# A change to a kernel

A Trainium2 kernel in raw Bass. Each change is traced through the code before it is run; then its result is given, and at the end why.

## The inputs

From the reference program:

~~~python
D_MODEL = 1024
BATCH = 1
SEQ = 256
DEPTH = 2
N_MEM = 256
BLOCK = 128
ROPE_THETA = 10000.0
EPS = 1e-6
NEG = -1e30
MAX_POS_OFFSET = 1024
A_HEADS = 8
A_KV_HEADS = 2
A_GROUP = A_HEADS // A_KV_HEADS
A_HD = 64
A_WINDOW = 128
B_HEADS = 8
B_Q_LORA = 384
B_KV_LORA = 256
B_NOPE = 64
B_ROPE = 32
B_V = 64
C_PATTERNS = ((128, 1), (512, 4), (2048, 16))
N_C_GROUPS = len(C_PATTERNS)
C_HEADS = 8
C_HD = 64
M_HEADS = 4
M_HD = 128
N_BRANCH = 4
BRANCH_W = 512
D_FF = 4 * D_MODEL
IN_SIZES = ((A_HEADS * A_HD, A_KV_HEADS * A_HD, A_KV_HEADS * A_HD, B_Q_LORA, B_KV_LORA, B_ROPE)
            + (C_HEADS * C_HD,) * (3 * N_C_GROUPS)
            + (M_HEADS * M_HD, N_BRANCH * D_MODEL))
N_IN = sum(IN_SIZES)
IN_SPLITS = tuple(int(s) for s in np.cumsum(IN_SIZES)[:-1])
kernel_name = 'hybrid_gated_swa_mla_dilated_mem_block'
_drawn_inputs = setup_inputs
def setup_inputs(seed: int = 0) -> dict:
    key = jax.random.key(seed)
    ks = jax.random.split(key, 32)
    f32 = jnp.float32
    L = DEPTH
    D = D_MODEL
    def nrm(k, shape, scale):
        return jax.random.normal(k, shape, f32) * scale
    def gain(k, shape):
        return 1.0 + 0.1 * jax.random.normal(k, shape, f32)
    x = nrm(ks[0], (BATCH, SEQ, D), 1.0)
    mem = nrm(ks[1], (BATCH, N_MEM, D), 1.0)
    offsets = jax.random.randint(ks[2], (BATCH, 1), 0, MAX_POS_OFFSET, dtype=jnp.int32)
    positions = (offsets + jnp.arange(SEQ, dtype=jnp.int32)[None, :]).astype(jnp.int32)
    return {
        'x': x,
        'mem': mem,
        'positions': positions,
        'g_mix': gain(ks[3], (L, D)),
        'w_in': nrm(ks[4], (L, D, N_IN), D ** -0.5),
        'b_gate': nrm(ks[5], (L, N_BRANCH * D), 0.1),
        'a_qn': gain(ks[6], (L, A_HD)),
        'a_kn': gain(ks[7], (L, A_HD)),
        'a_sink': nrm(ks[8], (L, A_HEADS), 0.5),
        'b_qa_norm': gain(ks[9], (L, B_Q_LORA)),
        'b_kva_norm': gain(ks[10], (L, B_KV_LORA)),
        'b_w_uq': nrm(ks[11], (L, B_Q_LORA, B_HEADS * (B_NOPE + B_ROPE)), B_Q_LORA ** -0.5),
        'b_w_ukv': nrm(ks[12], (L, B_KV_LORA, B_HEADS * (B_NOPE + B_V)), B_KV_LORA ** -0.5),
        'b_qn': gain(ks[13], (L, B_NOPE + B_ROPE)),
        'b_kn': gain(ks[14], (L, B_NOPE + B_ROPE)),
        'c_qn': gain(ks[15], (L, N_C_GROUPS, C_HD)),
        'c_kn': gain(ks[16], (L, N_C_GROUPS, C_HD)),
        'm_g_mem': gain(ks[17], (L, D)),
        'm_w_kv': nrm(ks[18], (L, D, 2 * M_HEADS * M_HD), D ** -0.5),
        'm_qn': gain(ks[19], (L, M_HD)),
        'm_kn': gain(ks[20], (L, M_HD)),
        'w_branch': nrm(ks[21], (L, N_BRANCH, BRANCH_W, D), BRANCH_W ** -0.5),
        'w_out': nrm(ks[22], (L, D, D), D ** -0.5),
        'g_mlp': gain(ks[23], (L, D)),
        'w_up': nrm(ks[24], (L, D, D_FF), D ** -0.5),
        'w_down': nrm(ks[25], (L, D_FF, D), D_FF ** -0.5),
    }
def setup_inputs(seed=0):
    import zlib
    import numpy as np
    out = dict(_drawn_inputs(seed))
    spreads = {}
    factors = {'b_gate': 4.575,
     'a_qn': 4.505,
     'a_kn': 4.406,
     'a_sink': 45.464,
     'b_qa_norm': 4.429,
     'b_qn': 4.456,
     'b_kn': 4.724,
     'c_qn': 4.92,
     'c_kn': 4.946,
     'm_g_mem': 5.206,
     'm_qn': 7.822,
     'm_kn': 8.0}
    for name, (base, spread) in spreads.items():
        noise = np.random.default_rng([zlib.crc32(name.encode()), seed]).standard_normal(out[name].shape)
        drawn = base * np.exp(spread * noise) if base else spread * noise
        out[name] = jnp.asarray(drawn.astype(out[name].dtype))
    for name, factor in factors.items():
        out[name] = (out[name] * factor).astype(out[name].dtype)
    return out
~~~

## The kernel

This version passes the check below. Parts that the changes do not touch are left out, as marked.

~~~python
from contextlib import ExitStack
import numpy as np
import concourse.bass as bass
from concourse import mybir
P = 128
F32 = mybir.dt.float32
F32R = mybir.dt.float32r
BF16 = mybir.dt.bfloat16
I32 = mybir.dt.int32
ALU = mybir.AluOpType
ACT = mybir.ActivationFunctionType
AX_X = mybir.AxisListType.X
D, S, DEPTH = 1024, 256, 2
TT = S // P
DC = D // P
HD, HR = 64, 32
A_H, A_KV = 8, 2
B_H, B_Q, B_C, B_R = 8, 384, 256, 32
B_W = HD + B_R
C_G, C_H = 3, 8
M_H, M_D = 4, 128
BW, FF = 512, 4 * D
DILATION = (1, 4, 16)
EPS, NEG, THETA = 1e-6, -1e30, 10000.0
COL = {"aq": 0, "akv": 512, "cq": 768, "ckv": 1152, "c": 1440, "mq": 1440 + 9 * 512, "gate": 1440 + 10 * 512}
N_IN = COL["gate"] + 4 * D
assert S == 2 * P and DILATION[0] == 1 and all(d % TT == 0 and d * P >= S for d in DILATION[1:])
C_BLOCKS = TT + C_G - 1
C_FROM = (0, P // 2, 0, P // 2)
assert len(C_FROM) == C_BLOCKS and S == 2 * P
UC, NW = 2, 512
RAW, RING = 4, 4
BANKS = 4
HEADS = "AMBC"
STATS, STAT_W, TOPS = 4, TT * A_H, 64
P_RING, PT_RING = {"C": 4, "": 4}, {"A": 4, "M": 2, "B": 8, "C": 2}
UPS, UW = FF // NW, 2 * P
GCOL = {"g_mix": 0, "g_mlp": DC, "m_g_mem": 2 * DC, "b_qa_norm": 3 * DC, "b_kva_norm": 3 * DC + 3,
        "m_qn": 3 * DC + 5, "m_kn": 3 * DC + 6, "b_qn": 3 * DC + 7, "b_kn": 3 * DC + 8}
G_COLS = 3 * DC + 9
GROW = {"aq": 0, "ak": HD, "bq": 8 * HD, "kr": 8 * HD + B_R}
GROW.update({"cq%d" % g: (2 + g) * HD for g in range(C_G)})
GROW.update({"ck%d" % g: (2 + C_G + g) * HD for g in range(C_G)})
GROW_W = 8 * HD + 2 * B_R
SCALE = {"A": HD ** -0.5, "B": B_W ** -0.5, "C": HD ** -0.5, "M": M_D ** -0.5}
MASK = {("A", 0): (0, P), ("A", 1): (P, S), ("B", 0): (0, P), ("B", 1): (P + S, S),
        ("C", 0): (P + 2 * S, C_BLOCKS * P), ("C", 1): (P + 2 * S + C_BLOCKS * P, C_BLOCKS * P)}
MASK_W = P + 2 * S + 2 * C_BLOCKS * P
STAT = {"h": ("h", 0), "y": ("r", 0), "lat": ("r", 0), "lat3": ("r", 3), "m": ("r", 0), "r0": ("r", 0), "r1": ("r", 4)}
LOADS = 7
ALL_LOADS = 9 * DEPTH - 1
FREQ = HD // 2 + B_R // 2
class Item:
    def __init__(self, kind, engine, cost, order, needs, a, since=0.0):
        self.since = since
        self.kind, self.engine, self.cost, self.order, self.needs, self.a = kind, engine, cost, order, needs, a
        self.opens, self.closed_by = 0, []
        self.banks, self.uses = [], []
        self.end, self.tail, self.led = None, None, False
    def glue(self, after):
        self.tail, after.led = after, True
        self.needs += [n for n in after.needs if n[0] is not self and n not in self.needs]
LOOK = {"PE": 0.1, "ACT": 0.25, "DVE": 0.25, "POOL": 0.0, "DMA": 0.0}
def arrange(items):
# ... lines 65 to 69 left out
    for it in items:
        missing[it] = len(it.needs)
        for before, _ in it.needs:
# ... lines 73 to 77 left out
    def open_banks(n):
        ready = sorted((0.0 if bank_closer[b] is None else bank_closer[b].end + hop, b) for b in range(BANKS)
                       if bank_closer[b] is None or bank_closer[b].end is not None)
        return ready[:n] if len(ready) >= n else None
    while left:
# ... lines 83 to 100 left out
        (begin, _), ready, it = best
        waiting[it.engine].remove((ready, it))
        end = begin
        for it in (it, it.tail) if it.tail else (it,):
# ... lines 105 to 114 left out
            for after in followers.get(it, ()):
                missing[after] -= 1
                if not missing[after] and not after.led:
# ... lines 118 to 120 left out
                    at = max(at, after.since)
                    waiting[after.engine].append((at, after))
    return placed
def act_cost(n, pointers=0):
    return 0.19 + n / 1200 + 0.09 * pointers
def dve_cost(n):
    return 0.155 + n / 960
def plan():
    items, last_of = [], {}
    units, jobs, steps = [], [], []
    n = {"chunk": 0, "norm": 0, "tok": 0, "step": 0, "tile": 0, "group": 0, "mix": 0, "gate": 0, "table": 0,
         "v": 0, "ready": 0, "pv": 0, "osplit": 0, "rotated": 0, "move": 0, "up": 0, "msplit": 0,
         "ring": 0, "scale": 0}
    axis = [0.0]
    def item(kind, engine, cost, needs, order=None, chain=None, since=0.0, **a):
        it = Item(kind, engine, cost, axis[0] if order is None else order,
                  [b if isinstance(b, tuple) else (b, None) for b in needs if b is not None], a, since)
        chain = kind if chain is None else chain
        if chain:
            if chain in last_of:
                it.needs.append((last_of[chain], None))
            last_of[chain] = it
        items.append(it)
        return it
    def count(what):
        n[what] += 1
        return n[what] - 1
    stat_turn, stat_last, tok_turns, tok_ready_at, tok_ready_of = {}, {}, {}, {}, {}
    plain_turns, plain_last = {}, {}
    unit_chunks = []
    held = {"sq": [], "x": [], "xjobs": (), "early": [], "heads": []}
    class Job:
        pass
    def new_job(w, cn):
        job = Job()
        job.j, job.w, job.cn, job.last, job.taken = len(jobs), w, cn, None, None
        jobs.append(job)
        return job
    def unit(w, row, kn, col, cn, l, stat, chunk, first, last, job=None, up=None, sides=((0, 1),)):
        u = len(units)
        units.append(dict(w=w, l=l, row=row, kn=kn, col=col, cn=cn))
        ahead = axis[0] - 9.0
        load = item("load", "DMA", kn * cn * 512 / 300e3,
                    [unit_chunks[u - RAW]["lo"] if u >= RAW else None], order=ahead, u=u)
        hi = item("hi", "ACT", act_cost(kn * cn), [(load, 1.2 if u < RAW else 2.0), unit_chunks[u - RING]["chunks"][-1] if u >= RING else None],
                  order=ahead, u=u)
        lo = item("lo", "DVE", dve_cost(kn * cn), [hi], order=ahead, u=u)
        own = []
        name, c0 = STAT[stat]
        for i, tts in [(i, tts) for tts in sides for i in range(kn)]:
            c = c0 + chunk + i
            begins, ends = first and i == 0, last and i == kn - 1
            needs = [lo, stat_last[name, c][0]]
            if begins and job is not None and job.j >= 2:
                needs.append(jobs[job.j - 2].taken)
            passes = 3 * len(tts) * (cn / 2400 + 0.0135) if up is None else 3 * cn // P * (S / 2400 + 0.0135)
            it = item("chunk", "PE", passes, needs, u=u, i=i, tts=tts, cn=cn, n=count("chunk"), job=job, up=up,
                      first=begins, last=ends, name=name, c=c, turn=stat_last[name, c][1])
            if begins and up is not None:
                up.opener = it
                it.opens = UW // P
            stat_last[name, c][2].append(it)
            own.append(it)
            axis[0] += it.cost
        unit_chunks.append(dict(load=load, lo=lo, chunks=own))
        (job or up).last = own[-1]
    def again(count_, job):
        for own in unit_chunks[-count_:]:
            for it in list(own["chunks"]):
                a = dict(it.a, n=count("chunk"), tts=(1,))
                other = item("chunk", "PE", it.cost, [own["lo"]], **a)
                stat_last[a["name"], a["c"]][2].append(other)
                own["chunks"].append(other)
                job.last = other
    def pieces(w, rows, col, cn, l, stat, row0=0, chunk0=0, part=None, job=None, fine=False):
        kc = rows // P
        job = new_job(w, cn) if job is None else job
        singles = 2 * UC if fine else 0
        room = UC * NW // cn
        for k in list(range(singles)) + list(range(singles, kc, room)):
            if part is None or part[0] <= k < part[1]:
                kn = 1 if k < singles else min(room, kc - k)
                unit(w, row0 + k * P, kn, col, cn, l, stat, chunk0 + k, k == 0, k + kn == kc, job=job)
        return job
    def norm(job, segs, factor, home=None, **k):
        q, tok = count("norm"), count("tok")
        if home is None:
# ... lines 208 to 216 left out
        job.taken = take
# ... lines 218 to 220 left out
        cost = sum(dve_cost(g["n"] * g["d"] * TT) + 0.25 for g in segs)
# ... lines 222 to 233 left out
        norms.append(dict(pow=pw, use=sc))
# ... lines 235 to 296 left out
    def turns(tok, count_, width, dest, mode="plain", gain=None, l=0, order=None):
        plain_turns[dest] = []
        for c in range(0, count_, 2):
            done, job = tok_ready_of[tok]
            turn(("tok", tok), [done], c, min(2, count_ - c), width, dest, mode, gain, l, order=order, home=homes[tok],
                 ready=tok_ready_at.get(tok), scaled=scaled_at.get(tok))
    def row_norm(source, l, factor, came, tt, **k):
        q = count("norm")
        sqr = item("square", "ACT", act_cost(D) + 0.2, list(came) + held["sq"] + [norms[q - STATS]["pow"] if q >= STATS else None],
                   since=15.0, order=axis[0] + 40.0 if factor == "mlp" else 8.0 if not l and source == "x" else None,
                   q=q, src=source, tt=tt, l=l, **k)
        sm = item("sums", "DVE", 0.5, [sqr], q=q, src=source, tt=tt, factor=factor)
        held["sq"] = [sm]
        pw = item("pow", "POOL", 0.56, [sm], q=q, w=1, src=source, tt=tt, factor=factor)
        norms.append(dict(pow=pw, use=sm))
        eps_at[factor] = sm
        factor_at[factor] = pw
    factor_at = {}
    def copy_values(job, dest, factor, takes, stage=None, after=None):
        v = count("v")
        it = item("copyv", "ACT", 1.3 if factor else 0.6, [job.last, factor_at.get(factor), after], order=axis[0] - 0.0, job=job, dest=dest, factor=factor, v=v, after=after,
                  takes=takes, root=factor_at.get(factor))
        values_at[dest] = it
        if takes:
            job.taken = it
        if stage:
            values_at[dest] = moved[stage] = item("vmove", "ACT", 1.5, [(it, 0.3)], job=job, dest=dest, stage=stage, k=count("move"))
        return it
# ... lines 325 to 353 left out
        each, side = sts[0]["blocks"], 2 if branch in "ABC" else 1
        cost = 0.108 * len(sts) * each + 0.35 if branch in "AC" else 0.216 * len(sts) * each + 0.05
# ... lines 356 to 372 left out
        for st, own in zip(sts, masks_of):
# ... lines 374 to 391 left out
        first, i = sts[0], sts[0]["i"]
        blocks = sum(P - q0 for q0 in C_FROM) / P if branch == "C" else first["blocks"]
        cost = 0.109 * len(sts) * blocks + 0.25 if branch != "M" else 0.218 * blocks
# ... lines 395 to 406 left out
    def split_outs(l, branch, dest, order):
        name, c0 = STAT[dest]
        came = [outs_at[l, branch, tt] for tt in range(TT)]
        readers = [r for c in range(BW // P) for r in stat_last.get((name, c0 + c), (None, None, []))[2]]
        k = count("osplit")
        hi = item("osplit_hi", "ACT", act_cost(BW * TT), came + readers, order=order, branch=branch, c0=c0, name=name, k=k,
                  groups=[on.a["group"]["opener"] for on in came], readers=max((r.a["n"] + 1 for r in readers), default=0))
        lo = item("osplit_lo", "DVE", dve_cost(BW * TT), [hi], order=order, branch=branch, c0=c0, name=name, k=k)
        split_at[branch] = lo
        for c in range(BW // P):
            stat_last[name, c0 + c] = (lo, lo, [])
    def split_mem(c, m, l, came, order):
        name, c0 = STAT["m"]
        readers = [r for i in range(m) for r in stat_last.get((name, c0 + c + i), (None, None, []))[2]]
        k = count("msplit")
        about = dict(c=c, m=m, l=l, k=k, half=c * TT // DC, gain="m_g_mem")
        hi = item("mem_hi", "ACT", m * act_cost(S, 1), [came] + readers, order=order, readers=max((r.a["n"] + 1 for r in readers), default=0),
                  **about)
        lo = item("mem_lo", "DVE", m * dve_cost(S), [hi], order=order, **about)
        for i in range(m):
            stat_last[name, c0 + c + i] = (lo, lo, [])
# ... lines 428 to 431 left out
    def heads_of(l, branch, heads):
        if branch == "A":
            together = [(h, A_H // A_KV + (h ^ 1), h + 1, A_H // A_KV + h) for h in range(0, A_H // A_KV, 2)]
        elif branch in "BC":
            together = [(h, h + 1) for h in range(0, heads, 2)]
        else:
            together = [(h,) for h in range(heads)]
        return [(l, branch, hs, tt, heads) for tt in range(TT) for hs in together]
    def spread(todo, start, end):
        here = axis[0]
        for i, a in enumerate(todo):
            axis[0] = start + (end - start) * i / len(todo)
            head_steps(*a)
        axis[0] = here
# ... lines 446 to 461 left out
    for l in range(DEPTH):
        def x_turns(c0, c1, dest, gain, came, jobs_needed, order=None):
            for c, m in [(c, 1) for c in range(c0, half)] * (not jobs_needed) + [(c, 2) for c in range(max(c0, 0 if jobs_needed else half), c1, 2)]:
                turn(("x", jobs_needed), came if jobs_needed else [(x_loads[min(c // 2, 2)], 1.2)], c, m, P, dest, "split", gain, l,
                     order=order if jobs_needed or c >= half else c - 20.0)
# ... lines 467 to 469 left out
        for tt in range(TT):
            row_norm("x", l, "mix", held["x"], tt, jobs=held["xjobs"])
        for tt in range(TT):
# ... lines 473 to 477 left out
        def w_in(col, cn, part=None, job=None, fine=False):
            return pieces("w_in", D, col, cn, l, "h", part=part, job=job, fine=fine)
# ... lines 480 to 577 left out
        for part in ((0, half), (half, DC)):
# ... lines 579 to 584 left out
        for cg in range(2):
# ... lines 586 to 597 left out
        for tt in range(TT):
            row_norm("x", l, "mlp", came, tt, jobs=tuple(half_jobs))
        axis[0] -= 4.0
        down = [new_job("w_down", BW) for _ in range(2)]
        def down_units(f, cg):
            if l + 1 == DEPTH and f == UPS - 1 and cg:
                for k in range(0, NW // P, UC):
                    unit("w_down", f * NW + k * P, UC, cg * BW, BW, l, "r%d" % (f % 2), k, False, k + UC == NW // P, job=down[cg],
                         sides=((0,),))
                down[cg].sides = [down[cg].last]
                again(2, down[cg])
                return
            for k in range(0, NW // P, UC):
                unit("w_down", f * NW + k * P, UC, cg * BW, BW, l, "r%d" % (f % 2), k, f == 0 and k == 0,
                     f == UPS - 1 and k + UC == NW // P, job=down[cg])
        for f in range(UPS):
            name, c0 = STAT["r%d" % (f % 2)]
            for part in range(NW // UW):
                up = Job()
                for k in range(0, DC, 2 * UC):
                    unit("w_up", k * P, 2 * UC, f * NW + part * UW, UW, l, "h", k, k == 0, k + 2 * UC == DC, up=up)
                cs = range(c0 + part * UW // P, c0 + (part + 1) * UW // P)
                k = count("up")
                about = dict(k=k, up=up, place=2 * (f % 2) + part, cs=cs, name=name)
                rl = item("up_relu", "ACT", UW // P * act_cost(S), [up.last] + ups_hi[k - 4:k - 3] if k >= 4 else [up.last], **about)
# ... lines 623 to 630 left out
                    stat_last[name, c] = (lo, lo, [])
            if f:
                for cg in range(2):
                    down_units(f - 1, cg)
        held["x"], held["xjobs"] = [], ()
        came, half_jobs, root = [], [], factor_at["mlp"]
        for cg in range(2):
            down_units(UPS - 1, cg)
            if l + 1 == DEPTH and cg:
                item("residual", "DVE", 0.7, [down[cg].sides[0], root], job=down[cg], cg=cg, tts=(0, 1), after=down[cg].sides[0], root=root)
                item("residual", "DVE", 0.7, [down[cg].last, root], job=down[cg], cg=cg, tts=(1, 2), after=down[cg].last, root=root)
                continue
            rs = item("residual", "DVE", 1.4, [down[cg].last, root], job=down[cg], cg=cg, order=axis[0] - 3.0, tts=(0, 2), after=down[cg].last,
                      root=root)
            down[cg].taken = rs
            came.append(rs)
            half_jobs.append(down[cg])
            if l + 1 < DEPTH:
                for c in range(cg * half, (cg + 1) * half, 2):
                    turn(("x", tuple(half_jobs)), list(came), c, 2, P, "h", "split", "g_mix", l + 1)
        held["x"], held["xjobs"] = came, tuple(half_jobs)
    placed = arrange(items)
    for k, it in enumerate(e for e in placed["ACT"] if e.kind == "evict" and e.a["mode"] == "split"):
        it.a["hi"] = k
    return units, jobs, placed, n, unit_chunks, homes
def hybrid_block(nc, x, mem, positions, inv_freq, g_mix, w_in, b_gate, a_qn, a_kn, a_sink, b_qa_norm, b_kva_norm,
                 b_w_uq, b_w_ukv, b_qn, b_kn, c_qn, c_kn, m_g_mem, m_w_kv, m_qn, m_kn, w_branch, w_out, g_mlp,
                 w_up, w_down, out):
    units, jobs, placed, count, unit_chunks, homes = plan()
# ... lines 660 to 665 left out
    for it in placed["PE"]:
# ... lines 667 to 672 left out
        if it.kind in ("turn", "scores", "pturn", "gains_turn"):
# ... lines 674 to 680 left out
    for it in placed["ACT"]:
# ... lines 682 to 684 left out
    for it in placed["DVE"]:
# ... lines 686 to 688 left out
    with ExitStack() as ctx:
        def sb(name, shape, dt=F32):
            return ctx.enter_context(nc.sbuf_tensor(name, shape, dt))
        def sem(name):
            return ctx.enter_context(nc.semaphore(name))
        xs = sb("xs", [P, TT, D])
# ... lines 695 to 716 left out
        sums, root = sb("sums", [P, STATS, STAT_W]), sb("root", [P, STATS, STAT_W])
# ... lines 718 to 721 left out
        factor = {n: sb("factor_" + n, [P, TT]) for n in ("mix", "mlp", "mem")}
        den = sb("den", [P, TOPS])
        at = [0]
        def part(n):
            at[0] += n
            return early[:, (at[0] - n) * S:at[0] * S]
# ... lines 728 to 739 left out
        mem_home = nc.dram_tensor("mem_home", [P, DC, S], F32, kind="Internal").ap()
# ... lines 741 to 754 left out
        def home_of(home):
            place = tok[:, home] if home in (0, 1) else (q_c if home[0] == "q" else k_c)[:, int(home[2])].rearrange("p c s -> p (c s)")
            return place.rearrange("p (t c) -> p t c", t=TT)
        lent = PT_RING["B"] - PT_RING["M"]
# ... lines 759 to 767 left out
        sides = {"qC%d" % g: q_c[:, g].rearrange("p c (t i) -> p c t i", t=TT) for g in range(C_G)}
        sides.update({"kC%d" % g: k_c[:, g].rearrange("p c (t i) -> p c t i", t=TT) for g in range(1, C_G)})
        outs = {"A": o_t[:, 0], "B": o_t[:, 1], "M": o_t[:, 2], "C": o_c}
        ps_d = ctx.enter_context(nc.psum_tensor("ps_d", [P, 2, TT, NW], F32))
        ps_b = ctx.enter_context(nc.psum_tensor("ps_b", [P, BANKS, NW], F32))
# ... lines 773 to 775 left out
        set_free = [sem("set_free%d" % i) for i in range(2)]
# ... lines 777 to 780 left out
        means_ready, root_ready = sem("means_ready"), sem("root_ready")
# ... lines 782 to 793 left out
        mem_rounded = sem("mem_rounded")
        gains_landed = sem("gains_landed")
        x_landed, freq_landed = [sem("x_landed%d" % i) for i in range(3)], sem("freq_landed")
        seeded = sem("seeded")
        pool_const, dve_const, ident_ready = sem("pool_const"), sem("dve_const"), sem("ident_ready")
        angle_ready, trig_ready, table_ready = sem("angle_ready"), sem("trig_ready"), sem("table_ready")
        g_first_landed, g_first_turned, g_first_kept = sem("g_first_landed"), sem("g_first_turned"), sem("g_first_kept")
        g_rows_landed = sem("g_rows_landed")
        dve_chain, pool_chain = sem("dve_chain"), sem("pool_chain")
        stored, half_added, part_added = sem("stored"), sem("half_added"), sem("part_added")
        block = ctx.enter_context(nc.Block())
        def set_value(job):
            return job.j // 2 + 1
        def turned(eng, t):
            eng.wait_ge(bank_full[t.banks[0]], t.a["full"][0])
        def emptied(eng, t):
            eng.wait_ge(bank_free[t.banks[0]], t.a["freed"][0])
        def left_by(eng, it):
            if it.kind == "vmove":
                eng.wait_ge(v_moved[it.a["k"] % 2], 16 * 2 * TT * (it.a["k"] // 2 + 1))
            else:
                eng.wait_ge(pv_done, it.a["k"] + 1)
        def up_place(places, a):
            return places.rearrange("p t d -> p (t d)")[:, a["place"] * NW:(a["place"] + 1) * NW].rearrange("p (c s) -> p c s", s=S)
        def unit_in(places, u):
            w = units[u]
            return places[:, u % RING, 0:w["kn"] * w["cn"]].rearrange("p (k n) -> p k n", n=w["cn"])
        def gain_of(a, c, wd=P):
            return g_all[0:wd, a["l"], GCOL[a["gain"]] + c:GCOL[a["gain"]] + c + 1]
        def den_of(st):
            return den[:, st["top"]:st["top"] + 1]
        def top_of(st):
            return neg_top[:, st["top"]:st["top"] + 1]
        def prob_of(st):
            return (prob_c if st["branch"] == "C" else prob)[:, st["slot"]]
        def by_halves(place, g):
            return place.rearrange("p (t g i) -> p g t i", t=TT, g=C_G - 1)[:, g - 1]
        def turned_prob_of(st):
            return turned_probs[st["branch"]][st["pt_slot"]]
        def row_gains(l):
            return [(g_row[:, GROW[n]:GROW[n] + g.shape[-1]], g) for n, g in
                    (("aq", a_qn[l:l + 1, :]), ("ak", a_kn[l:l + 1, :]),
                     ("cq0", c_qn.rearrange("l g d -> l (g d)")[l:l + 1, :]),
                     ("ck0", c_kn.rearrange("l g d -> l (g d)")[l:l + 1, :]),
                     ("bq", b_qn[l:l + 1, HD:B_W]), ("kr", b_kn[l:l + 1, HD:B_W]))] + [(sink[:], a_sink[l:l + 1, :])]
        x_rows = x.rearrange("b (t p) d -> p (b t) d", p=P)
        @block.sync
        def _(sp):
            at_u = {}
            for u, w in enumerate(units):
                if u >= RAW:
                    sp.wait_ge(lo_split, u - RAW + 1)
                l, r0 = w["l"], w["l"] * rows[w["w"]] + w["row"]
                src = flat[w["w"]][r0:r0 + w["kn"] * P, w["col"]:w["col"] + w["cn"]]
                sp.dma_start(unit_in(raw, u), src.rearrange("(k p) n -> p k n", p=P))\
                    .then_inc(raw_landed[u % RAW], 16)
                if u == 5:
                    sp.dma_start(xs[:, :, NW:D], x_rows[:, :, NW:D]).then_inc(x_landed[2], 16)
                if u == 4:
                    sp.dma_start(pos_in.bitcast(I32), positions.rearrange("b (t p) -> p (b t)", p=P),
                                 allow_slow_non_contiguous=True).then_inc(freq_landed, 16)
                    sp.dma_start(inv_in, inv_freq.broadcast_to([P, FREQ])).then_inc(freq_landed, 16)
                if l == 0 and u >= 9 or l and units[u - 1]["l"] < l:
                    at_u[l] = min(at_u.get(l, u), u)
                if l in at_u:
                    if l and u == at_u[l]:
                        sp.wait_ge(gain_table, count["table"] // DEPTH * l)
                    for dst, src in row_gains(l)[2 * (u - at_u[l]):2 * (u - at_u[l]) + 2]:
                        sp.dma_start(dst, src.broadcast_to([P, src.shape[1]]), allow_slow_non_contiguous=True).then_inc(gains_landed, 16)
            to = out.rearrange("b (t p) d -> p (b t) d", p=P)
            first, second = jobs[-2], jobs[-1]
            sp.wait_ge(set_free[first.j % 2], set_value(first))
            sp.dma_start(to[:, :, 0:NW], xs[:, :, 0:NW]).then_inc(stored, 16)
            sp.wait_ge(half_added, 1)
            sp.dma_start(to[:, 0, NW:D], xs[:, 0, NW:D]).then_inc(stored, 16)
            sp.wait_ge(set_free[second.j % 2], set_value(second))
            sp.dma_start(to[:, 1, NW:D], xs[:, 1, NW:D]).then_inc(stored, 16)
            sp.wait_ge(stored, 48)
        @block.gpsimd
        def _(pool):
            nc.gpsimd.memset(no_mask[:], 0.0).then_inc(seeded, 1)
            nc.gpsimd.memset(ident[:], 0.0).then_inc(pool_chain, 1)
            nc.gpsimd.memset(power[:], -0.5)
            nc.gpsimd.memset(inverse[:], -1.0)
            nc.gpsimd.memset(g_rows, 1.0).then_inc(pool_chain, 1)
            pool.wait_ge(pool_chain, 2)
            nc.gpsimd.affine_select(out=ident[:], in_=ident[:], compare_op=ALU.not_equal, fill=1.0, base=0,
# ... lines 881 to 892 left out
            for it in placed["POOL"]:
                a = it.a
                if it.kind == "pow":
# ... lines 896 to 898 left out
                    by = inverse[:] if a["factor"] == "mlp" else power[:, 0:w]
                    nc.gpsimd.tensor_tensor(to, sums[:, slot, 0:w], by, ALU.pow).then_inc(root_ready, 1)
                elif it.kind == "table":
                    i, rw, rope = a["i"], a["rw"], a["rope"]
# ... lines 903 to 939 left out
        def _(act):
            act.dma_start(xs[:, :, 0:2 * P], x_rows[:, :, 0:2 * P]).then_inc(x_landed[0], 16)
            act.dma_start(g_first, g_mix[0].rearrange("(c p) -> c p", p=P)).then_inc(g_first_landed, 16)
            act.dma_start(xs[:, :, 2 * P:NW], x_rows[:, :, 2 * P:NW]).then_inc(x_landed[1], 16)
            act.wait_ge(seeded, 1)
            nc.scalar.activation(nothing[:], no_mask[:], ACT.Sin)
            gained = False
            for it in placed["ACT"]:
                a = it.a
                if it.kind == "keep_first":
                    act.wait_ge(g_first_turned, 1)
                    nc.scalar.activation(g_all[:, 0, 0:DC], ps_d[:, 1, 1, 0:DC], ACT.Copy).then_inc(g_first_kept, 1)
                elif it.kind == "gains_kept":
                    t = a["of"]
# ... lines 954 to 957 left out
                elif it.kind == "hi":
                    u = a["u"]
                    act.wait_ge(raw_landed[u % RAW], 16 * (u // RAW + 1))
                    if u >= RING:
                        act.wait_ge(unit_done, unit_chunks[u - RING]["chunks"][-1].a["n"] + 1)
                    nc.scalar.activation(unit_in(w_hi, u), unit_in(raw, u), ACT.Copy).then_inc(hi_split, 1)
                elif it.kind == "sines":
# ... lines 965 to 998 left out
                    job, seg, tile = a["job"], a["segs"][0], home_of(homes[a["tok"]])
# ... lines 1000 to 1139 left out
        def _(dve):
            chain = [0]
            def link(ins):
                chain[0] += 1
                ins.then_inc(dve_chain, 1)
                dve.wait_ge(dve_chain, chain[0])
            def rotated(a):
                seg, rope = a["segs"][-1], a["rope"]
                rw = B_R if rope in ("bq", "kr") else HD
                n, st = seg["n"], seg.get("st", seg["d"])
                if rope == "kr":
                    region = kr[:].unsqueeze(2)
                else:
                    tile = home_of(homes[a["tok"]])
                    region = tile[:, :, 0:n * st].rearrange("p t (h d) -> p t h d", d=st)[:, :, :, st - rw:st]
                return region, rot[:, 0:TT * n * rw].rearrange("p (t h d) -> p t h d", t=TT, d=rw), rw
            gained = False
            for it in placed["DVE"]:
# ... lines 1158 to 1251 left out
                        nc.vector.tensor_scalar(eps_f[a["factor"]][:, a["tt"]:a["tt"] + 1], v, EPS, None, ALU.mult)\
# ... lines 1253 to 1355 left out
                elif it.kind == "oevict":
# ... lines 1357 to 1359 left out
                    if a["branch"] == "C":
                        to = outs["C"].rearrange("p c (q t) -> p c t q", t=TT)
                    nc.vector.tensor_copy(to[:, :, a["tt"]], ps_b[:, b].rearrange("p (c q) -> p c q", q=P)).then_inc(bank_free[b], 1)
                elif it.kind == "osplit_lo":
                    dve.wait_ge(o_hi_split, a["k"] + 1)
                    hi, lo = (y[:, a["c0"]:a["c0"] + BW // P] for y in stat[a["name"]])
                    nc.vector.tensor_tensor(lo, outs[a["branch"]], hi.bitcast(F32), ALU.subtract).then_inc(o_split, 1)
                elif it.kind == "gate":
                    i, job = a["i"], a["job"]
                    dve.wait_ge(unit_done, job.last.a["n"] + 1)
                    dve.wait_ge(bias_landed[i % 2], 16 * (i // 2 + 1))
                    dve.wait_ge(root_ready, a["root"].a["q"] + 1)
                    dve.wait_ge(pv_done, a["pv"].a["k"] + 1)
                    for tt in range(TT):
                        last = nc.vector.scalar_tensor_tensor(out=gated[:, i % 2, tt], in0=ps_d[:, job.j % 2, tt],
                                                              scalar=factor["mix"][:, tt:tt + 1], in1=bias[:, i % 2],
                                                              op0=ALU.mult, op1=ALU.add)
                    last.then_inc(set_free[job.j % 2], 1)
                elif it.kind == "mix":
                    i, job, cg = a["i"], a["job"], a["cg"]
# ... lines 1380 to 1385 left out
                    nc.vector.scalar_tensor_tensor(out=dst, in0=gated[:, i % 2], scalar=1.0, in1=ps_d[:, job.j % 2],
                                                   op0=ALU.add, op1=ALU.mult).then_inc(set_free[job.j % 2], 1)
                    if not a["first"]:
                        dve.wait_ge(set_free[job.j % 2], set_value(job))
                        nc.vector.tensor_tensor(y, y, dst, ALU.add).then_inc(y_added, 1)
                elif it.kind == "up_lo":
                    dve.wait_ge(up_rounded, a["k"] + 1)
                    hi, lo = (y[:, a["cs"][0]:a["cs"][-1] + 1] for y in stat[a["name"]])
                    nc.vector.tensor_tensor(lo, up_place(squared, a), hi.bitcast(F32), ALU.subtract).then_inc(up_split, 1)
                elif it.kind == "residual":
                    job, cg, (t0, t1) = a["job"], a["cg"], a["tts"]
                    dve.wait_ge(unit_done, a["after"].a["n"] + 1)
                    if a["root"] is not None:
                        dve.wait_ge(root_ready, a["root"].a["q"] + 1)
                        for tt in range(t0, t1):
                            xc = xs[:, tt, cg * NW:(cg + 1) * NW]
                            last = nc.vector.scalar_tensor_tensor(out=xc, in0=ps_d[:, job.j % 2, tt], scalar=factor["mlp"][:, tt:tt + 1],
                                                                  in1=xc, op0=ALU.mult, op1=ALU.add)
                        last.then_inc(half_added if t1 == 1 else set_free[job.j % 2], 1)
                        continue
                    c0, c1 = a["cols"]
                    xc = xs[:, t0:t1, cg * NW + c0:cg * NW + c1]
                    nc.vector.tensor_tensor(xc, ps_d[:, job.j % 2, t0:t1, c0:c1], xc, ALU.add)\
                        .then_inc(set_free[job.j % 2] if c1 == NW else part_added, 1)
                else:
                    assert False, it.kind
        @block.tensor
        def _(pe):
            def idle_turns(n):
                for _ in range(n):
                    nc.tensor.transpose(ps_d[:, 1, 0, 0:P], ident[:], ident[:])
            pe.wait_ge(ident_ready, 1)
            idle_turns(14)
            for it in placed["PE"]:
# ... lines 1420 to 1422 left out
                for b, closes, count_freed in a["prior"]:
                    if closes is not None and closes.kind == "mask":
                        pe.wait_ge(masked, closes.a["e"] + 1)
                    elif closes is not None:
                        pe.wait_ge(bank_free[b], count_freed)
                if it.kind == "gains_first":
                    pe.wait_ge(g_first_landed, 16)
                    nc.tensor.transpose(ps_d[:, 1, 1, 0:DC], g_first, ident[0:DC, 0:DC]).then_inc(g_first_turned, 1)
                elif it.kind == "gains_turn":
                    b, n_rows = it.banks[0], DEPTH * G_COLS
                    pe.wait_ge(g_rows_landed, 16 * ALL_LOADS)
                    nc.tensor.transpose(ps_b[:, b, 0:n_rows], g_rows, ident[0:n_rows, 0:n_rows]).then_inc(bank_full[b], 1)
                elif it.kind == "chunk":
                    job, up = a["job"], a["up"]
                    if a["first"] and job is not None and job.j >= 2:
                        pe.wait_ge(set_free[job.j % 2], set_value(job) - 1)
                    if a["turn"].kind == "osplit_lo":
                        pe.wait_ge(o_split, a["turn"].a["k"] + 1)
                    elif a["turn"].kind == "mem_lo":
                        pe.wait_ge(mem_split, a["turn"].a["k"] + 1)
                    elif a["turn"].kind == "up_lo":
                        pe.wait_ge(up_split, a["turn"].a["k"] + 1)
                    else:
                        emptied(pe, a["turn"])
                    if a["i"] == 0 or 1 not in a["tts"]:
                        pe.wait_ge(lo_split, a["u"] + 1)
                    hi, lo = stat[a["name"]]
                    if up is not None:
                        for c, b in enumerate(up.opener.banks):
                            wh, wl = (unit_in(w, a["u"])[:, a["i"], c * P:(c + 1) * P] for w in (w_hi, w_lo))
                            o = ps_b[:, b, 0:S]
                            nc.tensor.matmul(o, wh, hi[:, a["c"]], start=a["first"], stop=False)
                            nc.tensor.matmul(o, wh, lo[:, a["c"]], start=False, stop=False)
                            last = nc.tensor.matmul(o, wl, hi[:, a["c"]], start=False, stop=a["last"])
                        last.then_inc(unit_done, 1)
                        continue
                    wh, wl = (unit_in(w, a["u"])[:, a["i"]] for w in (w_hi, w_lo))
                    for tt in a["tts"]:
                        o = ps_d[:, job.j % 2, tt, 0:a["cn"]]
                        cut = slice(tt * P, (tt + 1) * P)
                        nc.tensor.matmul(o, hi[:, a["c"], cut], wh, start=a["first"], stop=False)
                        nc.tensor.matmul(o, hi[:, a["c"], cut], wl, start=False, stop=False)
                        last = nc.tensor.matmul(o, lo[:, a["c"], cut], wh, start=False, stop=a["last"])
                    last.then_inc(unit_done, 1)
                elif it.kind == "turn":
                    (src, i), b, m, wd = a["source"], it.banks[0], a["m"], a["width"]
                    if src == "tok":
                        if a["ready"] is not None:
                            pe.wait_ge(tok_ready, a["ready"] + 1)
                        else:
                            pe.wait_ge(scaled, a["scaled"] + 1)
                    elif src == "x":
                        if not i:
                            pe.wait_ge(x_landed[min(a["c"] // 2, 2)], 16)
                        for job in i:
                            pe.wait_ge(set_free[job.j % 2], set_value(job))
                        if a["piece"]:
                            pe.wait_ge(part_added, a["piece"])
                    elif src == "mem":
                        for tt in range(TT):
                            pe.wait_ge(mem_landed[tt], 16 * (a["l"] + 1))
                    elif src == "Y":
                        pe.wait_ge(y_added, a["mixed"].a["added"])
                    for k in range(m * TT):
                        c, tt = a["c"] + k // TT, k % TT
# ... lines 1488 to 1524 left out
                elif it.kind == "pturn":
                    st, b = a["st"], it.banks[0]
                    pe.wait_ge(prob_scaled, st["s"] + 1)
                    for k in range(a["m"]):
                        last = nc.tensor.transpose(ps_b[:, b, k * P:(k + 1) * P], prob_of(st)[:, k * P:(k + 1) * P], ident[:])
                    last.then_inc(bank_full[b], 1)
                elif it.kind == "pv":
# ... lines 1532 to 1536 left out
                    for v in a["values"]:
                        if a["first"]:
                            if v.kind == "vmove":
                                left_by(pe, v)
                            elif v.a["takes"]:
                                pe.wait_ge(set_free[v.a["job"].j % 2], set_value(v.a["job"]))
                            else:
                                pe.wait_ge(v_ready, v.a["shared"])
                    d = M_D if branch == "M" else HD
                    if branch == "C":
# ... lines 1547 to 1560 left out
_INS = ["x", "mem", "positions", "inv_freq", "g_mix", "w_in", "b_gate", "a_qn", "a_kn", "a_sink", "b_qa_norm",
        "b_kva_norm", "b_w_uq", "b_w_ukv", "b_qn", "b_kn", "c_qn", "c_kn", "m_g_mem", "m_w_kv", "m_qn", "m_kn",
        "w_branch", "w_out", "g_mlp", "w_up", "w_down"]
def kernel(**inputs):
# ... lines 1565 to 1570 left out
    for name in _INS:
        a = np.ascontiguousarray(inputs[name])
        arrays[f"in_{name}_dram"] = a
        args.append(nc.dram_tensor(f"in_{name}_dram", a.shape, mybir.dt.from_np(a.dtype), kind="ExternalInput").ap())
    out = nc.dram_tensor("out_0_dram", (1, S, D), F32, kind="ExternalOutput").ap()
# ... lines 1576 to 1579 left out
~~~

## The check

Each version is built for the chip and then run in the instruction-level simulator with its race detector on. The run must end, and the outputs must be finite and agree with the reference within bounds. A version can fail by a data race, a semaphore race, a deadlock, NaN or inf, wrong values, a read of memory that it has not written, or a refusal by the build. The simulator fills memory that was never written with NaN and refuses most reads of bytes that still belong to an earlier tile. The race detector takes semaphore waits and drains, with what follows from them, as order. Queue order serves between TensorE's matmuls and transposes, except in the row-tile case below; on another engine it does not order a compute instruction's write after an earlier compute instruction's read, whatever the distance. It also counts as data races, when nothing orders them, two engines on one PSUM bank and 32-partition quadrant, reads included; two matmuls from different row tiles of one tiling mode into one bank and quadrant; and two Pool instructions in which different Q7 cores both read or both write the same 16 partitions, the cores being counted from each operand's start partition. A wait on an engine's compute instruction covers its earlier compute instructions. Most reads of SBUF or PSUM bytes last written under another tensor's name are refused, padding included.

## Change 1, to the kernel above

~~~diff
--- before.py
+++ after.py
@@ -29,6 +29,7 @@
 C_FROM = (0, P // 2, 0, P // 2)
 assert len(C_FROM) == C_BLOCKS and S == 2 * P
 UC, NW = 2, 512
+LAST_COLS = ((0, 3 * P), (3 * P, NW))
 RAW, RING = 4, 4
 BANKS = 4
 HEADS = "AMBC"
@@ -184,14 +185,15 @@
             axis[0] += it.cost
         unit_chunks.append(dict(load=load, lo=lo, chunks=own))
         (job or up).last = own[-1]
-    def again(count_, job):
-        for own in unit_chunks[-count_:]:
-            for it in list(own["chunks"]):
-                a = dict(it.a, n=count("chunk"), tts=(1,))
-                other = item("chunk", "PE", it.cost, [own["lo"]], **a)
+    def again(count_, job, lent):
+        mine = [(own, it) for own in unit_chunks[-count_:] for it in own["chunks"]]
+        for part, cols in enumerate(LAST_COLS):
+            for own, it in mine:
+                a = dict(it.a, n=count("chunk"), tts=(1,), part=part, cols=cols, lent=lent, first=it is mine[0][1], last=it is mine[-1][1])
+                other = item("chunk", "PE", 3 * ((cols[1] - cols[0]) / 2400 + 0.0135), [own["lo"], lent.taken], **a)
                 stat_last[a["name"], a["c"]][2].append(other)
                 own["chunks"].append(other)
-                job.last = other
+            job.sides.append(other)
     def pieces(w, rows, col, cn, l, stat, row0=0, chunk0=0, part=None, job=None, fine=False):
         kc = rows // P
         job = new_job(w, cn) if job is None else job
@@ -605,11 +607,14 @@
                     unit("w_down", f * NW + k * P, UC, cg * BW, BW, l, "r%d" % (f % 2), k, False, k + UC == NW // P, job=down[cg],
                          sides=((0,),))
                 down[cg].sides = [down[cg].last]
-                again(2, down[cg])
+                again(2, down[cg], down[0])
                 return
             for k in range(0, NW // P, UC):
                 unit("w_down", f * NW + k * P, UC, cg * BW, BW, l, "r%d" % (f % 2), k, f == 0 and k == 0,
                      f == UPS - 1 and k + UC == NW // P, job=down[cg])
+            if l + 1 == DEPTH and f == UPS - 2 and cg:
+                down[cg].main = down[cg].last
+                down[cg].main.a["stops"] = (1,)
         for f in range(UPS):
             name, c0 = STAT["r%d" % (f % 2)]
             for part in range(NW // UW):
@@ -637,11 +642,15 @@
         for cg in range(2):
             down_units(UPS - 1, cg)
             if l + 1 == DEPTH and cg:
-                item("residual", "DVE", 0.7, [down[cg].sides[0], root], job=down[cg], cg=cg, tts=(0, 1), after=down[cg].sides[0], root=root)
-                item("residual", "DVE", 0.7, [down[cg].last, root], job=down[cg], cg=cg, tts=(1, 2), after=down[cg].last, root=root)
+                about = dict(job=down[cg], cg=cg, root=root)
+                item("residual", "DVE", 0.7, [down[cg].main, root], tts=(1, 2), after=down[cg].main, cols=(0, NW), signal=None, **about)
+                item("residual", "DVE", 0.7, [down[cg].sides[0], root], tts=(0, 1), after=down[cg].sides[0], cols=(0, NW), signal="part", **about)
+                for part, (side, cols) in enumerate(zip(down[cg].sides[1:], LAST_COLS)):
+                    item("residual", "DVE", dve_cost(cols[1] - cols[0]), [side, root], tts=(1, 2), after=side, cols=cols, lent=down[0], part=part,
+                         signal="set" if part else "part", **about)
                 continue
             rs = item("residual", "DVE", 1.4, [down[cg].last, root], job=down[cg], cg=cg, order=axis[0] - 3.0, tts=(0, 2), after=down[cg].last,
-                      root=root)
+                      root=root, cols=(0, NW), signal="set")
             down[cg].taken = rs
             came.append(rs)
             half_jobs.append(down[cg])
@@ -800,7 +809,8 @@
         g_first_landed, g_first_turned, g_first_kept = sem("g_first_landed"), sem("g_first_turned"), sem("g_first_kept")
         g_rows_landed = sem("g_rows_landed")
         dve_chain, pool_chain = sem("dve_chain"), sem("pool_chain")
-        stored, half_added, part_added = sem("stored"), sem("half_added"), sem("part_added")
+        stored, part_final, part_added = sem("stored"), sem("part_final"), sem("part_added")
+        most_added = sem("most_added")
         block = ctx.enter_context(nc.Block())
         def set_value(job):
             return job.j // 2 + 1
@@ -864,11 +874,14 @@
             first, second = jobs[-2], jobs[-1]
             sp.wait_ge(set_free[first.j % 2], set_value(first))
             sp.dma_start(to[:, :, 0:NW], xs[:, :, 0:NW]).then_inc(stored, 16)
-            sp.wait_ge(half_added, 1)
+            sp.wait_ge(part_final, 1)
             sp.dma_start(to[:, 0, NW:D], xs[:, 0, NW:D]).then_inc(stored, 16)
+            end = NW + LAST_COLS[1][0]
+            sp.wait_ge(part_final, 2)
+            sp.dma_start(to[:, 1, NW:end], xs[:, 1, NW:end]).then_inc(stored, 16)
             sp.wait_ge(set_free[second.j % 2], set_value(second))
-            sp.dma_start(to[:, 1, NW:D], xs[:, 1, NW:D]).then_inc(stored, 16)
-            sp.wait_ge(stored, 48)
+            sp.dma_start(to[:, 1, end:D], xs[:, 1, end:D]).then_inc(stored, 16)
+            sp.wait_ge(stored, 64)
         @block.gpsimd
         def _(pool):
             nc.gpsimd.memset(no_mask[:], 0.0).then_inc(seeded, 1)
@@ -1395,15 +1408,23 @@
                 elif it.kind == "residual":
                     job, cg, (t0, t1) = a["job"], a["cg"], a["tts"]
                     dve.wait_ge(unit_done, a["after"].a["n"] + 1)
+                    c0, c1 = a["cols"]
                     if a["root"] is not None:
                         dve.wait_ge(root_ready, a["root"].a["q"] + 1)
+                        if "lent" in a:
+                            dve.wait_ge(most_added, 1)
                         for tt in range(t0, t1):
-                            xc = xs[:, tt, cg * NW:(cg + 1) * NW]
-                            last = nc.vector.scalar_tensor_tensor(out=xc, in0=ps_d[:, job.j % 2, tt], scalar=factor["mlp"][:, tt:tt + 1],
+                            xc = xs[:, tt, cg * NW + c0:cg * NW + c1]
+                            src = ps_d[:, a["lent"].j % 2, a["part"], 0:c1 - c0] if "lent" in a else ps_d[:, job.j % 2, tt, c0:c1]
+                            last = nc.vector.scalar_tensor_tensor(out=xc, in0=src, scalar=factor["mlp"][:, tt:tt + 1],
                                                                   in1=xc, op0=ALU.mult, op1=ALU.add)
-                        last.then_inc(half_added if t1 == 1 else set_free[job.j % 2], 1)
+                        if a["signal"] == "set":
+                            last.then_inc(set_free[job.j % 2], 1)
+                        elif a["signal"] == "part":
+                            last.then_inc(part_final, 1)
+                        else:
+                            last.then_inc(most_added, 1)
                         continue
-                    c0, c1 = a["cols"]
                     xc = xs[:, t0:t1, cg * NW + c0:cg * NW + c1]
                     nc.vector.tensor_tensor(xc, ps_d[:, job.j % 2, t0:t1, c0:c1], xc, ALU.add)\
                         .then_inc(set_free[job.j % 2] if c1 == NW else part_added, 1)
@@ -1434,7 +1455,10 @@
                     nc.tensor.transpose(ps_b[:, b, 0:n_rows], g_rows, ident[0:n_rows, 0:n_rows]).then_inc(bank_full[b], 1)
                 elif it.kind == "chunk":
                     job, up = a["job"], a["up"]
-                    if a["first"] and job is not None and job.j >= 2:
+                    if "lent" in a:
+                        if a["first"]:
+                            pe.wait_ge(set_free[a["lent"].j % 2], set_value(a["lent"]))
+                    elif a["first"] and job is not None and job.j >= 2:
                         pe.wait_ge(set_free[job.j % 2], set_value(job) - 1)
                     if a["turn"].kind == "osplit_lo":
                         pe.wait_ge(o_split, a["turn"].a["k"] + 1)
@@ -1457,12 +1481,15 @@
                         last.then_inc(unit_done, 1)
                         continue
                     wh, wl = (unit_in(w, a["u"])[:, a["i"]] for w in (w_hi, w_lo))
+                    c0, c1 = a["cols"] if "lent" in a else (0, a["cn"])
+                    wh, wl = wh[:, c0:c1], wl[:, c0:c1]
                     for tt in a["tts"]:
-                        o = ps_d[:, job.j % 2, tt, 0:a["cn"]]
+                        o = ps_d[:, a["lent"].j % 2, a["part"], 0:c1 - c0] if "lent" in a else ps_d[:, job.j % 2, tt, 0:a["cn"]]
                         cut = slice(tt * P, (tt + 1) * P)
+                        stop = a["last"] or tt in a.get("stops", ())
                         nc.tensor.matmul(o, hi[:, a["c"], cut], wh, start=a["first"], stop=False)
                         nc.tensor.matmul(o, hi[:, a["c"], cut], wl, start=False, stop=False)
-                        last = nc.tensor.matmul(o, lo[:, a["c"], cut], wh, start=False, stop=a["last"])
+                        last = nc.tensor.matmul(o, lo[:, a["c"], cut], wh, start=False, stop=stop)
                     last.then_inc(unit_done, 1)
                 elif it.kind == "turn":
                     (src, i), b, m, wd = a["source"], it.banks[0], a["m"], a["width"]
~~~

### Trace

1. The diff, hunk by hunk.
- `LAST_COLS = ((0, 3 * P), (3 * P, NW))`: columns 0:384 and 384:512.
- `again` gains `lent`. It emits the tt=1 chunks twice, once per column part, with new `first`/`last`/`cols`/`part`, a need on `lent.taken`, and entries in `job.sides`.
- `down_units`: passes `down[0]` as `lent`; records `main` and `stops` at f = UPS - 2, cg = 1, last layer.
- Residual items: four for the last half (main, side 0, part 0, part 1); the ordinary one gains `cols` and `signal`.
- Semaphores: `half_added` becomes `part_final`; `most_added` is new.
- SP: four output stores instead of three, final wait 64.
- DVE residual: column slices, a lent source in `ps_d`, a wait on `most_added`, three signal targets.
- PE chunk: another free wait, column slices of `wh`/`wl`, output into the lent set, `stop` from `stops`.

2. Work list by hand. UPS = 4096/512 = 8, UC = 2, NW // P = 4. The up loop ends at f = 7 with `down_units(6, 0)` and `down_units(6, 1)`. The second meets `f == UPS - 2 and cg`, so `main` is its last chunk. Then come `down_units(7, 0)`, its residual, and `down_units(7, 1)`, which emits two units of two chunks with `tts=(0,)`. `unit_chunks[-2:]` names exactly those two. `mine` is fully built before the appends, so it holds 4 pairs and cannot grow. Part 0 makes 4 chunks and part 1 makes 4.
`first` is true on `mine[0][1]` and `last` on `mine[-1][1]` in each part. `job.sides.append(other)` sits in the part loop, giving `[side0, part0_last, part1_last]`; `zip(sides[1:], LAST_COLS)` pairs them correctly.

3. Does `lent.taken` exist when `again` runs? The cg = 0 trip executes `down[cg].taken = rs` before the cg = 1 trip calls `down_units`. Likewise `down[1].main` was set in the f = 7 trip of the up loop. Both are present. `dict(it.a, ...)` has no key clashing with the named parameters of `item`.

4. Chunk numbering. `n=count("chunk")` is taken as each item is created and the "chunk" chain keeps creation order on PE. `last.then_inc(unit_done, 1)` fires once per chunk, so `unit_done >= n + 1` stays exact for `main`, side 0, part 0 and part 1.

5. Is the product complete for tt = 1? The old set bank [down1, 1] receives f = 0..6, started at f = 0, k = 0 (`f == 0 and k == 0`). Its last chunk has `tts` (0, 1); `tt in a.get("stops", ())` stops tt = 1 only, while tt = 0 continues to side 0 and stops with `last`. The f = 7 share for tt = 1 goes to the lent banks: 4 K-chunks times 384 columns in [down0, 0], and 4 times 128 columns in [down0, 1]. Three matmuls run per chunk (hi·wh, hi·wl, lo·wh) on the same slice `wh[:, c0:c1], wl[:, c0:c1]`. Nothing is dropped or doubled.

6. Accumulate bits. Each `ps_d[:, set, tt]` is 512 fp32, one 2 KiB bank. The Trainium skill's PSUM page says a first matmul clears the bits over the whole bank for its quadrants, so two groups open in one bank and quadrant, each begun by such a first matmul, would damage each other. Part 0 and part 1 use `a["part"]` = 0 and 1, different banks, and the down0 group in both has finished. `start=a["first"]` is true on part 0's first K-chunk and again on part 1's. The next two matmuls of the first chunk have `start=False` on identical columns and add.

7. Can PE overwrite down0 before DVE reads it? PE waits `set_free[lent.j % 2] >= set_value(lent)` on each part's first chunk. The cg = 0 residual carries `signal="set"`, increments on its tt = 1 instruction, and so covers the tt = 0 read too. That increment is the one SP awaited before the change with the same value. Later parts follow in TensorE order. No later use of that set exists.

8. PSUM collisions on the other banks. The main residual reads [down1, 1] after `unit_done >= main.n + 1`. PE thereafter writes [down0, 0], [down0, 1], then [down1, 0] for side 0, then the lent banks; the new `o` never names [down1, 1] again. Side 0's residual reads [down1, 0] after its last chunk, while PE is in the lent banks. Part 0's residual reads [down0, 0] while PE may write [down0, 1]: another bank. Part 1's residual waits for PE's final chunk.

9. Deadlock? The DVE residual chain is rs, main, side 0, part 0, part 1. Of that chain, PE's part 0 needs only rs, which waits for the down0 chunks, all earlier in PE order. Main waits for a chunk earlier still. Each part residual waits `most_added >= 1`, incremented by main earlier in the chain. The waits form no cycle. The body of `arrange` is partly left out; the printed needs match these waits.

10. xs on DVE. Main writes xs[:, 1, 512:1024]; part 0 reads and writes 512:896, part 1 896:1024. Would the same-engine read see stale values? The vector-engine page says the pipeline flush alone does not protect a read after a write, and names a semaphore as one thing that does. `dve.wait_ge(most_added, 1)` stands before both part reads and `last.then_inc(most_added, 1)` is on main's one instruction. Parts are disjoint from each other, and side 0 touches tt = 0.
Main now writes xs earlier than before. Earlier readers are the mlp squares, covered by `root_ready` through sums and pow, and the x turns that feed `h` and the up chunks, whose PE reads precede the main chunk. Closed.

11. Operand shapes. For part 0, `src` is `ps_d[:, set, 0, 0:384]` against xs[:, 1, 512:896]; for part 1, `[..., 1, 0:128]` against 896:1024. The scalar is `factor["mlp"][:, 1:2]`, as `tts=(1, 2)`. One PSUM input, one SBUF input, output SBUF: legal. Arithmetic is x + f·(sum to f = 6) + f·(f = 7 share), equal up to rounding.

12. Other residual items. `c0, c1 = a["cols"]` is now read first by all. The root-less ones already read `a["cols"]`; the printed ones with `root` now carry `cols` and `signal`. The layer-0 ones use the shared `rs` with `signal="set"`, the same single increment as before. Lines 586-597 are left out; a rooted item there cannot be ruled in from print.

13. Semaphore counts at the end. down1 raises `set_free` once, by part 1. `part_final` goes to 1 by side 0 and to 2 by part 0, both from DVE in chain order, so a wait for 1 means side 0. `most_added` rises once. `stored` gets 4 × 16 = 64 from four DMAs and only the full total is awaited, so partial counts are never interpreted.

14. Stores. end = 512 + 384 = 896. Store 2 takes tt = 0 columns 512:1024 after `part_final` 1; store 3 takes tt = 1 512:896 after 2; store 4 takes 896:1024 after `set_free[second.j % 2]`. The `part_final` 2 increment follows main, whose completion part 0 awaited. DVE writes during store 1 are at columns 512 and above, disjoint from 0:512. The whole output is covered once.

15. Weight ring. The part chunks re-read both last units; no later unit exists to refill these slots. `lo_split` is awaited at `i == 0` and, for i = 1, was awaited by the same unit's earlier chunks. `job.last` for down1 is now side 0's last chunk; the printed residuals use `sides` and `main`, not it.

16. Weighing: no fault is met on printed lines. The riskiest access is the part-0 matmul with `start` into the lent bank of down0, closed by `pe.wait_ge(set_free[a["lent"].j % 2], set_value(a["lent"]))`; next is the xs re-read, closed by `most_added`. The forecast is a pass, with the remaining doubt in left-out planning lines.

Verdict before the run: it passes the check (chance of passing: 90 in 100).

### Result

The version passed the check. It also gave the right result on a Trainium2 chip.

## Why change 1 passed

A near version failed with a data race:

~~~text
RaceCondition: Single-core race (core 0)
READ(xs) without proper synchronization with prior op WRITE(xs) which is DVE instruction #1308, but this READ is only synchronized with DVE instructions through #1307.
Prior Instruction I-6341 : DVE TensorScalarPtr wait:S[root_ready]>=42 out=[dt.float32@xs_set+1536:[[2048, 128], [1, 512]]] in=[dt.float32@ps_d_set+1536:[[2048, 128], [1, 512]], dt.float32@factor_mlp_set+1:[[2, 128], [1, 1]], dt.float32@xs_set+1536:[[2048, 128], [1, 512]]] op0=AluOpType.mult reverse0=False op1=AluOpType.add reverse1=False apply_transpose=False is_tensor_scalar_addr=False is_scalar_tensor_tensor=True is_tensor_tensor_scan=False negate_second_output=False 
[cut]
~~~

From that version to this one:

~~~diff
--- before.py
+++ after.py
@@ -811,4 +811,5 @@
         dve_chain, pool_chain = sem("dve_chain"), sem("pool_chain")
         stored, part_final, part_added = sem("stored"), sem("part_final"), sem("part_added")
+        most_added = sem("most_added")
         block = ctx.enter_context(nc.Block())
         def set_value(job):
@@ -1411,4 +1412,6 @@
                     if a["root"] is not None:
                         dve.wait_ge(root_ready, a["root"].a["q"] + 1)
+                        if "lent" in a:
+                            dve.wait_ge(most_added, 1)
                         for tt in range(t0, t1):
                             xc = xs[:, tt, cg * NW + c0:cg * NW + c1]
@@ -1420,4 +1423,6 @@
                         elif a["signal"] == "part":
                             last.then_inc(part_final, 1)
+                        else:
+                            last.then_inc(most_added, 1)
                         continue
                     xc = xs[:, t0:t1, cg * NW + c0:cg * NW + c1]
~~~

The riskiest place is xs[:, 1, 512:1024]. It now gets two additions on the DVE: the `main` residual adds the sum through f = 6 over all 512 columns, then the two lent parts add the f = 7 share over 512:896 and 896:1024. In the kernel before the change, the last layer's second half had one residual per tt, so no such re-read existed there.

`last.then_inc(most_added, 1)` on the main instruction and `dve.wait_ge(most_added, 1)` before each part order it. The near version lacked exactly these lines and the semaphore. Its message names DVE #1308 as the writer: output `xs_set+1536`, 512 columns, which is 1024 + 512, the main residual. The reader is cut off; it is likely the part 0 residual. Its `unit_done` wait reaches the DVE through PE's waits on DVE semaphores: `lo_split`, `up_split` and the `set_free` of the cg = 0 residual. The last of these is likely the #1307 of the message, and none covers main.

The rule comes from the message, and the Trainium skill's vector-engine page agrees: queue order and the DRAIN do not make a same-engine read-after-write safe. That page also measures one intervening DVE op as removing the stale read, and the side 0 residual stands between main and part 0. The near version on a chip: not run.

The lent banks hold through PE's wait on `set_free[a["lent"].j % 2]` and through separate banks for the two parts.

The trace in hindsight. Step 10 decided it: it found the second read of the columns that main wrote, asked for a semaphore and closed on `most_added`, the very lines the near version lacked. Steps 6, 7 and 8 closed the other real risk, the borrowed PSUM banks. Steps 9 and 12 leaned on left-out lines, the body of `arrange` and possible rooted residuals in the omitted block, and marked them as unseen; the result settles both doubts for this build.

To carry over. When a single accumulate into an SBUF region is split into several read-modify-writes on VectorE, check that each later one has before it a wait that covers the earlier write, such as one on a semaphore raised by that write or by a later VectorE compute instruction, or an explicit drain. Waits on the matmuls that feed it do not cover that write unless PE's own waits before those matmuls covered it.
